# A change to a kernel

A Trainium2 kernel in raw Bass. Each change is traced through the code before it is run; then its result is given, and at the end why.

## The inputs

From the reference program:

~~~python
D_MODEL = 1024
BATCH = 1
SEQ = 512
DEPTH = 2
N_MIXERS = 2
EPS = 1e-6
SSM_EXPAND = 2
SSM_D_INNER = SSM_EXPAND * D_MODEL
SSM_HEAD_DIM = 64
SSM_HEADS = SSM_D_INNER // SSM_HEAD_DIM
SSM_GROUPS = 8
SSM_HEADS_PER_GROUP = SSM_HEADS // SSM_GROUPS
SSM_STATE = 128
SSM_CONV = 4
SSM_CHUNK = 128
SSM_BC_DIM = SSM_GROUPS * SSM_STATE
SSM_CONV_DIM = SSM_D_INNER + 2 * SSM_BC_DIM
SSM_IN_DIM = SSM_D_INNER + SSM_CONV_DIM + SSM_HEADS
ATT_HEAD_DIM = 64
ATT_Q_HEADS = D_MODEL // ATT_HEAD_DIM
ATT_KV_HEADS = 4
ATT_GQA = ATT_Q_HEADS // ATT_KV_HEADS
ATT_WIDTH = ATT_Q_HEADS * ATT_HEAD_DIM
ATT_KV_WIDTH = ATT_KV_HEADS * ATT_HEAD_DIM
ATT_IN_DIM = 2 * ATT_WIDTH + 2 * ATT_KV_WIDTH
WINDOW = 128
ATT_BLOCK = 128
ROPE_THETA = 500000.0
ROPE_DIM = ATT_HEAD_DIM // 4
N_SSM_LAYERS = (DEPTH + 1) // 2
N_ATT_LAYERS = DEPTH // 2
DEPTH_2 = 1
GDN_HEADS = 4
GDN_HEAD_DIM = 128
MLSTM_HEADS = 4
MLSTM_HEAD_DIM = 128
GDN_W = GDN_HEADS * GDN_HEAD_DIM
CONV_WIDTH = 4
GDN_CHUNK = 64
def setup_inputs(seed=0):
    out = dict(first_inputs(seed))
    for name, value in second_inputs(seed + 1).items():
        if name != "x":
            out[name + "_2"] = value
    return out
def setup_inputs(seed=0):
    import zlib
    import numpy as np
    out = dict(_drawn_inputs(seed))
    spreads = {}
    factors = {'att_sinks': 7.412,
     'norm_mix_w_2': 8.0,
     'gdn_norm_w_2': 22.122,
     'mlstm_i_bias_2': 41.374,
     'mlstm_norm_w_2': 64.0,
     'norm_xa_w_2': 22.646,
     'norm_mem_w_2': 22.414,
     'norm_ffn_w_2': 64.0,
     'peer_u_2': 2.676,
     'norm_final_w_2': 32.342}
    for name, (base, spread) in spreads.items():
        noise = np.random.default_rng([zlib.crc32(name.encode()), seed]).standard_normal(out[name].shape)
        drawn = base * np.exp(spread * noise) if base else spread * noise
        out[name] = __import__('jax').numpy.asarray(drawn.astype(out[name].dtype))
    for name, factor in factors.items():
        out[name] = (out[name] * factor).astype(out[name].dtype)
    return out
~~~

## The kernel

This version passes the check below. Parts that the changes do not touch are left out, as marked.

~~~python
from contextlib import ExitStack
import concourse.bass as bass
from concourse import mybir
F32 = mybir.dt.float32
F32R = mybir.dt.float32r
U32 = mybir.dt.uint32
I32 = mybir.dt.int32
ALU = mybir.AluOpType
ACT = mybir.ActivationFunctionType
AX = mybir.AxisListType
P = 128
SEQ = 512
TT = SEQ // P
D = 1024
DT = D // P
EPS = 1e-6
RING = 4
UNIT = 1024
H_AT, PARTS_AT = 122, 154
DI = 2048
HEADS, HD = 32, 64
# ... lines 22 to 24 left out
XS_T, BC_T = DI // P, GROUPS * STATE // P
CM_T = XS_T + 2 * BC_T
QH, KVH, AD = 16, 4, 64
QW, KVW = QH * AD, KVH * AD
# ... lines 29 to 32 left out
GH, GD = 4, 128
MH, MD = 4, 128
MEM = 256
# ... lines 36 to 39 left out
    def __init__(self, eng, sem, start=0):
        self.eng, self.sem, self.n, self.turn = eng, sem, start, None
# ... lines 42 to 51 left out
        self.turn, self.n = (i, per, self.n), 0
    def end_loop(self, count):
        _, per, base = self.turn
        assert self.n == per
        self.turn, self.n = None, base + count * per
class Machine:
    def __init__(self, nc, ctx, ins, out):
        self.nc, self.ins, self.out = nc, ins, out
        self.spent = []
        self.steps_at = {}
        self.unit = 0
        self.streamed = 0
        self.banks = [ctx.enter_context(nc.psum_tensor(f"bank{i}", [P, 512], F32)) for i in range(8)]
# ... lines 65 to 68 left out
        self.w_split = ctx.enter_context(nc.semaphore("w_split"))
        self.w_held = ctx.enter_context(nc.semaphore("w_held"))
        self.w_used = ctx.enter_context(nc.semaphore("w_used"))
        self.split = 0
        self.parts = None
        self.dve_step = ctx.enter_context(nc.semaphore("dve_step"))
# ... lines 75 to 77 left out
        self.ident = sb("ident", [P, P])
# ... lines 79 to 81 left out
        self.after = sb("after", [P, P])
# ... lines 83 to 86 left out
        self.kept = nc.dram_tensor("xa_kept", [2, P, MT * D], F32, kind="Internal").ap()
    def sem(self, scope, name):
        handle = self.nc.alloc_semaphore(name)
        scope.callback(self.spent.append, handle)
        return handle
    def clear_signals(self):
        self.nc.clear_and_free_semaphores(self.spent)
        self.nc.all_engine_barrier()
        self.spent = []
    def open_parts(self, scope):
        self.parts = scope.enter_context(self.nc.sbuf_tensor(f"w_parts_{self.unit}", [P, 2, 2, UNIT], F32R))
    def at(self, kb, name, shape, dtype=F32):
        return self.nc.alloc_sbuf_tensor_at(name, shape, dtype, offset=self.floor + int(kb * 1024))
    def place_parts(self):
        self.parts = self.at(PARTS_AT, f"w_parts_{self.unit}", [P, 2, 2, UNIT], F32R)
    def steps(self, eng, sem):
        return Steps(eng, sem, self.steps_at.get(id(sem), 0))
    def keep(self, steps):
        self.steps_at[id(steps.sem)] = steps.n
# ... lines 106 to 110 left out
    def col(self, name, i=0, n=1):
        at = self.ins["col_at"][name] + i
        return self.cols[:, at:at + n]
def stream_weights(m, sp, n):
# ... lines 115 to 130 left out
def split_weights(m, pool, n):
# ... lines 132 to 134 left out
    def four(i, first, fresh):
        for s in range(RING):
# ... lines 137 to 141 left out
            high, low = (m.parts[:, s % 2, x, :] for x in range(2))
# ... lines 143 to 151 left out
def split_ahead(m, pool, n, parts=None, pause=None):
    for u in range(m.split, m.split + n):
        high, low = ((m.parts if parts is None else parts)[:, u % 2, x, :] for x in range(2))
# ... lines 155 to 161 left out
        pool.tensor_tensor(low, m.ring[:, u % RING, :], high, ALU.subtract).then_inc(m.w_split, 1)
    m.split += n
PASSES = ((0, 0), (0, 1), (1, 0))
def columns_out(m, pe, n, rhs, width, free, free0, banks):
    u0 = m.unit
    m.unit += n
    with pe.Fori(0, n // RING) as i:
        for s in range(RING):
            pe.wait_ge(m.w_split, i * RING + (u0 + s + 1))
            pe.wait_ge(free, i * RING + (free0 + s))
            mm = column(m, pe, s, rhs, banks[s][:, 0:width])
            mm.then_inc(m.w_used, 1)
def column(m, pe, s, rhs, out, ready=None):
    for k in range(DT):
        if ready is not None:
            pe.wait_ge(ready, k + 1)
        for a, b in PASSES:
            mm = pe.matmul(out, m.parts[:, s % 2, a, k * P:(k + 1) * P], rhs[b][:, k, :],
                           start=(k == 0 and (a, b) == PASSES[0]), stop=(k == DT - 1 and (a, b) == PASSES[-1]))
# ... lines 181 to 187 stand in the diff
            m.unit += 1
            pe.wait_ge(m.w_split, u + 1)
            if ready is not None and c == 0:
                pe.wait_ge(ready, 2 * kk + 2)
# ... lines 192 to 197 stand in the diff
                                       m.parts[:, u % 2, b, (k % 2) * 512:(k % 2 + 1) * 512],
                                       start=(k == 0 and (a, b) == PASSES[0]),
                                       stop=(k == kt - 1 and (a, b) == PASSES[-1]), skip_group_check=True)
                if kk == kt // 2 - 1:
                    if t < tiles - 1:
                        mm.then_inc(done, 1)
            mm.then_inc(m.w_used, 1)
            after(c, kk)
def wait_tokens(m, eng, u0, kt, tiles, done, c, t):
    if t < tiles - 1:
        eng.wait_ge(done, (tiles - 1) * c + t + 1)
    else:
        eng.wait_ge(m.w_used, u0 + (c + 1) * kt // 2)
class NormTurn:
    def __init__(self, m, c, name, src, turned, gain, tiles, width, banks, kb, kb_diag):
        self.m, self.src, self.turned = m, src, turned
        self.gain, self.tiles, self.width, self.banks = gain, tiles, width, banks
# ... lines 215 to 217 left out
        sem = lambda n: m.sem(c, f"{name}_{n}")
        self.sums_ready, self.mean_ready, self.rstd_ready, self.diag_ready = sem("sums"), sem("mean"), sem("rstd"), sem("diag")
        self.turned_in_bank, self.high_ready, self.turned_ready = sem("bank"), sem("high"), sem("turned")
# ... lines 221 to 240 left out
    def tensor(self, pe, ks):
        pe.wait_ge(self.diag_ready, self.tiles)
        for k in ks:
            if k >= len(self.banks):
                pe.wait_ge(self.turned_ready, k - len(self.banks) + 1)
            for t in range(self.tiles):
                mm = pe.matmul(self.banks[k % len(self.banks)][:, t * P:(t + 1) * P], self.src[:, t, k * P:(k + 1) * P],
                               self.diag[:, t, :], start=True, stop=True)
            mm.then_inc(self.turned_in_bank, 1)
    def scalar_turned(self, act):
        for k in range(self.width // P):
            act.wait_ge(self.turned_in_bank, k + 1)
            act.activation(self.turned[0][:, k, :], self.banks[k % len(self.banks)][:, 0:self.tiles * P], ACT.Copy,
                           scale=self.gain(k)).then_inc(self.high_ready, 1)
    def vector_turned(self, dve):
        for k in range(self.width // P):
            dve.wait_ge(self.high_ready, k + 1)
            dve.scalar_tensor_tensor(self.turned[1][:, k, :], self.banks[k % len(self.banks)][:, 0:self.tiles * P], self.gain(k),
                                     self.turned[0][:, k, :], ALU.mult, ALU.subtract).then_inc(self.turned_ready, 1)
# ... lines 260 to 264 left out
        self.squared, self.mean_ready, self.ready = (m.sem(c, name + x) for x in ("_squared", "_mean", "_ready"))
# ... lines 266 to 280 left out
    def scalar(self, act):
        act.wait_ge(self.mean_ready, 1)
        act.activation(self.stat[:, 0, :], self.stat[:, 2, :], ACT.Sqrt).then_inc(self.ready, 1)
        act.wait_ge(self.ready, 1)
class RowOf:
    def __init__(self, m, c, name, kb, rms, bank):
        self.m, self.rms, self.bank = m, rms, bank
        self.diag = m.at(kb, name + "_diag", [P, TT, P])
        self.row = m.at(kb + 2, name + "_row", [P, SEQ])
        self.diag_ready, self.done = m.sem(c, name + "_diag"), m.sem(c, name + "_done")
# ... lines 291 to 294 left out
    def tensor(self, pe):
        pe.wait_ge(self.diag_ready, TT)
        for t in range(TT):
            mm = pe.matmul(self.bank[:, t * P:(t + 1) * P], self.m.ones[:, :], self.diag[:, t, :], start=True, stop=True)
        mm.then_inc(self.done, 1)
# ... lines 300 to 302 left out
class Turn:
    def __init__(self, m, c, name, src, h, gain, bank):
        self.m, self.src, self.h, self.gain, self.bank = m, src, h, gain, bank
        self.in_bank, self.high_ready, self.ready = (m.sem(c, name + x) for x in ("_in_bank", "_high", "_ready"))
    def tensor(self, pe, k, t):
        mm = pe.transpose(self.bank(k)[:, t * P:(t + 1) * P], self.src[:, t, k * P:(k + 1) * P], self.m.ident[:, :])
        if t == TT - 1:
            mm.then_inc(self.in_bank, 1)
    def scalar(self, act, k):
        act.wait_ge(self.in_bank, k + 1)
        act.activation(self.h[0][:, k, :], self.bank(k)[:, :], ACT.Copy, scale=self.gain(k)).then_inc(self.high_ready, 1)
    def vector(self, dve, k):
        dve.wait_ge(self.high_ready, k + 1)
        dve.scalar_tensor_tensor(self.h[1][:, k, :], self.bank(k)[:, :], self.gain(k), self.h[0][:, k, :],
                                 ALU.mult, ALU.subtract).then_inc(self.ready, 1)
LOWER, UPPER = 0, 4
GATED_AHEAD = 4
AHEAD = 2
class Out:
    def __init__(self, m, c, name, kt, lhs, lhs_ready, h, gain):
        self.m, self.kt, self.lhs, self.lhs_ready = m, kt, lhs, lhs_ready
        self.out_done, self.added = m.sem(c, name + "_out_done"), m.sem(c, name + "_added")
        self.u0 = m.unit
        self.turn = Turn(m, c, name + "_turn", m.resid, h, gain, self.turn_bank)
    def bank_of(self, ch, t):
        return self.m.banks[(UPPER, LOWER)[ch] + t]
    def wait(self, eng, ch, t):
        wait_tokens(self.m, eng, self.u0, self.kt, TT, self.out_done, ch, t)
class PlainOut(Out):
# ... lines 332 to 340 stand in the diff
                pe.wait_ge(self.added, TT)
# ... lines 342 to 348 stand in the diff
                if t == 0:
                    pe.wait_ge(self.turn.ready, k - 3)
                self.turn.tensor(pe, k, t)
    def vector(self, dve, step):
        for ch in range(2):
            for t in range(TT):
                self.wait(dve, ch, t)
                here = self.m.resid[:, t, ch * 512:(ch + 1) * 512]
                dve.tensor_tensor(here, here, self.bank_of(ch, t)[:, :], ALU.add).then_inc(self.added, 1)
# ... lines 358 to 376 left out
    def __init__(self, m, c, name, kt, lhs, lhs_ready, h, gain, rms, y, junk, kb, post, extra=None):
        super().__init__(m, c, name, kt, lhs, lhs_ready, h, gain)
        self.rms, self.y, self.junk, self.extra = rms, y, junk, extra
# ... lines 380 to 384 left out
        self.gain_loaded, self.squared, self.weighed, self.half_mean, self.root_ready = (
            m.sem(c, name + x) for x in ("_gain_loaded", "_squared", "_weighed", "_half_mean", "_root"))
# ... lines 387 to 390 left out
    def tensor(self, pe, before_bank=nothing, beside=nothing):
        tokens_out(self.m, pe, 2, self.kt, self.lhs, TT, self.out_done, before_bank, self.bank_of, self.lhs_ready, beside)
        for t in range(TT):
            pe.wait_ge(self.added, t + 1)
            for k in range(DT):
                if t == 0 and k >= 4:
                    pe.wait_ge(self.weighed, TT + k - 3)
                self.turn.tensor(pe, k, t)
# ... lines 399 to 454 left out
        block = c.enter_context(nc.Block())
        @block.sync
        def _(sp):
            load_tokens(m, sp, 0)
            sp.dma_start(m.cols[:, :], m.ins["cols"]).then_inc(m.cols_loaded, 16)
# ... lines 460 to 484 left out
        buffers = mamba_out_attention_in(m, z_gate, mem_h)
# ... lines 486 to 522 left out
        self.m, self.width, self.banks = m, width, banks
        self.w = m.at(kb, name + "_w", [P, DT, width])
        self.parts = m.at(kb + 1, name + "_w_parts", [P, 2, DT, width], F32R)
        self.narrow = m.at(kb + 3, name + "_narrow", [P, SEQ])
        self.loaded, self.split, self.done, self.copied = (m.sem(c, f"{name}_{n}") for n in
                                                           ("loaded", "split", "done", "copied"))
    def tensor(self, pe, h):
        wide, turned = self.banks
# ... lines 531 to 541 left out
    def scalar(self, act, dst, rms):
        act.wait_ge(self.done, 1)
        act.activation(self.narrow[0:self.width, :], self.banks[0][0:self.width, :], ACT.Copy).then_inc(self.copied, 1)
        act.wait_ge(self.done, 2)
        for t in range(TT):
            act.activation(dst[:, t, :], self.banks[1][:, t * self.width:(t + 1) * self.width], ACT.Copy, scale=rms.of(t))
def mamba_in(m, z_gate, conved, dt_raw, rows):
    nc, ins = m.nc, m.ins
    ZC = DI // 512
    with ExitStack() as c:
        sem = lambda n: m.sem(c, n)
# ... lines 553 to 556 left out
        rms = RootMean(m, c, "ssm_norm", 110, 1)
        row = RowOf(m, c, "ssm_rstd", 111, rms, m.banks[LOWER + 3])
        turn = Turn(m, c, "ssm_turn", m.resid, h, lambda k: m.col("pre_norm0", k), lambda k: m.banks[UPPER + k % 4])
# ... lines 560 to 564 left out
        block = c.enter_context(nc.Block())
# ... lines 566 to 578 left out
        def _(pool):
            split_weights(m, pool, 4 * ZC + CM_T)
            split_small(pool, raw.w, raw.parts, raw.loaded, raw.split)
# ... lines 582 to 590 left out
            def before_bank(ch, t):
                if ch == 1 and t == 0:
                    pe.wait_ge(turn.ready, DT)
                if ch >= 2:
                    pe.wait_ge(z_read, 4 * (ch - 2) + t + 1)
# ... lines 596 to 604 left out
        def _(dve):
            step = m.steps(dve, m.dve_step)
            for k in range(DT):
                turn.vector(dve, k)
            rms.vector(dve, step)
            row.vector_diag(dve)
            row.vector(dve, step)
            convolve(m, dve, step, CM_T, u1, "ssm_conv_w", "ssm_conv_b", row.row[:, :], acc, silu_done, conv_done)
            m.keep(step)
# ... lines 614 to 932 left out
    nc, ins = m.nc, m.ins
    qk, v, gate = (m.at(33, "att_qk", [P, TT, QW + KVW]), m.at(53, "att_v", [P, TT, KVW]), m.at(57, "att_gate", [P, TT, QW]))
    with ExitStack() as c:
        turned = [m.at(33 + 32 * x, f"ssm_y_{y}", [P, XS_T, SEQ], F32R) for x, y in enumerate(("high", "low"))]
# ... lines 937 to 939 left out
        kt = XS_T
# ... lines 941 to 943 left out
        rms = RootMean(m, c, "att_norm", 97.25, 1)
# ... lines 945 to 950 left out
        block = c.enter_context(nc.Block())
        @block.sync
        def _(sp):
            out.sync(sp)
            stream_weights(m, sp, kt)
            project.sync(sp)
        @block.gpsimd
        def _(pool):
            split_weights(m, pool, kt)
            split_ahead(m, pool, RING, pause=(out.added, TT))
            split_weights(m, pool, project.units - RING)
# ... lines 962 to 969 left out
            def beside(ch, kk):
                if ch == 0 and kk < kt // 2 - TURNED_FIRST // 2:
                    turn_gated(range(2 * kk + TURNED_FIRST, 2 * kk + TURNED_FIRST + 2))
# ... lines 973 to 1006 left out
    def __init__(self, m, c, name, src, turned, tiles, width, banks, gain=None):
        self.gain = gain
        self.m, self.src, self.turned, self.tiles, self.width, self.banks = m, src, turned, tiles, width, banks
        self.turned_in_bank = m.sem(c, name + "_bank")
        self.high_ready = m.sem(c, name + "_high")
        self.turned_ready = m.sem(c, name + "_turned")
# ... lines 1013 to 1018 left out
    def tensor(self, pe, ks):
        for k in ks:
            if k >= len(self.banks):
                pe.wait_ge(self.turned_ready, k - len(self.banks) + 1)
            for t in range(self.tiles):
                mm = pe.transpose(self.banks[k % len(self.banks)][:, t * P:(t + 1) * P], self.src[:, t, k * P:(k + 1) * P],
                                  self.m.ident[:, :])
            mm.then_inc(self.turned_in_bank, 1)
    def scalar_turned(self, act):
        for k in range(self.width // P):
            act.wait_ge(self.turned_in_bank, k + 1)
            act.activation(self.turned[0][:, k, :], self.banks[k % len(self.banks)][:, 0:self.tiles * P], ACT.Copy,
                           scale=self.gain(k) if self.gain else 1.0)\
               .then_inc(self.high_ready, 1)
    def vector_turned(self, dve):
        for k in range(self.width // P):
            dve.wait_ge(self.high_ready, k + 1)
            bank = self.banks[k % len(self.banks)][:, 0:self.tiles * P]
            if self.gain:
                dve.scalar_tensor_tensor(self.turned[1][:, k, :], bank, self.gain(k), self.turned[0][:, k, :],
                                         ALU.mult, ALU.subtract).then_inc(self.turned_ready, 1)
            else:
                dve.tensor_tensor(self.turned[1][:, k, :], bank, self.turned[0][:, k, :], ALU.subtract)\
                   .then_inc(self.turned_ready, 1)
def attention(m, qk, v, gate, mem_h):
    nc = m.nc
    turned = m.at(73, "att_turned", [P, (QW + KVW) // P, SEQ])
# ... lines 1046 to 1050 left out
        sem = lambda n: m.sem(c, n)
        self.m, self.qk, self.v, self.gate, self.h, self.h_ready, self.rms, self.u0 = m, qk, v, gate, h, h_ready, rms, u0
# ... lines 1053 to 1058 left out
        self.done, self.read, self.pos_loaded, self.sin_ready, self.ang_ready = (
            sem("att_in_done"), sem("att_in_read"), sem("att_pos_loaded"), sem("att_sin_ready"), sem("att_ang_ready"))
    def bank_of(self, ch, t):
        return self.m.banks[(UPPER, LOWER)[ch % 2] + t]
# ... lines 1063 to 1066 left out
        def before_bank(ch, t):
            if ch == 0:
                pe.wait_ge(self.h_ready, max(2, t + 1))
            if ch >= 2:
                pe.wait_ge(self.read, TT * (ch - 2) + t + 1)
# ... lines 1072 to 1077 left out
        qk, v, gate = self.qk, self.v, self.gate
        act.wait_ge(self.ang_ready, 1)
        act.activation(self.ang[:, 3:5, :, :], self.ang[:, 1:3, :, :], ACT.Sin).then_inc(self.sin_ready, 1)
        for ch in range(self.CH):
# ... lines 1082 to 1109 left out
        c2 = round((2 * math.pi - c1) * 2.0 ** 19) / 2.0 ** 19
# ... lines 1111 to 1131 left out
def attention_core(m, qk, v, gate, turned, mem_h):
# ... lines 1133 to 1135 left out
    with ExitStack() as c:
        sem = lambda n: m.sem(c, n)
# ... lines 1138 to 1163 left out
        block = c.enter_context(nc.Block())
        @block.sync
        def _(sp):
            sp.dma_start(sinks[:, :], m.row("att_sinks", QH)).then_inc(sink_loaded, 16)
            stream_weights(m, sp, N)
            sp.wait_ge(side_copied, copies_before(max(turn_after)) + 2)
            sp.dma_start(m.kept[0], mem_v[:, :, :].rearrange("p t d -> p (t d)")).then_inc(side_stored, 16)
            sp.wait_ge(side_copied, N + len(turn_after))
            sp.dma_start(m.kept[1], mem_k[:, :, :].rearrange("p k n -> p (k n)")).then_inc(side_stored, 16)
            sp.wait_ge(side_stored, 32)
        @block.gpsimd
        def _(pool):
            pool.memset(mask[:, :], 0.0).then_inc(mask_made, 1)
            pool.wait_ge(mask_made, 1)
            pool.affine_select(out=mask[:, 0:P], in_=mask[:, 0:P], compare_op=ALU.is_gt, fill=1e30, base=0,
                               pattern=[[1, P]], channel_multiplier=-1)
            pool.affine_select(out=mask[:, P:], in_=mask[:, P:], compare_op=ALU.is_ge, fill=1e30, base=0,
                               pattern=[[-1, P]], channel_multiplier=1).then_inc(mask_made, 1)
            split_weights(m, pool, N)
            split_ahead(m, pool, AHEAD)
# ... lines 1184 to 1257 left out
        def _(dve):
            step = m.steps(dve, m.dve_step)
            def least(u):
# ... lines 1261 to 1265 left out
                for b in range(2):
                    bank = m.banks[2 * (u % 2) + b][:, :].rearrange("p (x k) -> p x k", x=2)[:, :, lo:]
                    here = dve.scalar_tensor_tensor(
# ... lines 1269 to 1301 left out
        def _(act):
# ... lines 1303 to 1314 left out
            for u in range(N):
# ... lines 1316 to 1329 left out
                if u in turn_after:
                    half, t = turn_after[u]
                    act.wait_ge(side_turned, 2 * half + t + 1)
                    act.activation(mem_v[:, t, half * 512:(half + 1) * 512], side[:, :], ACT.Copy).then_inc(side_copied, 1)
            turned_copy(N - 1)
MT = MEM // P
HC_T = 3 * GH + 2 * MH
NL = 2 * GH
def hybrid(m, qk, gate):
    nc = m.nc
    with ExitStack() as c:
        sb = lambda n, s, d=F32: c.enter_context(nc.sbuf_tensor(n, s, d))
        conved = sb("hyb_conved", [P, HC_T, SEQ])
        h_gate = sb("hyb_gate", [P, TT, D])
        v_one = sb("hyb_v_one", [P, TT, MH, MD + 1])
        small = sb("hyb_small", [P, TT, 16])
        rows = m.at(121, "hyb_rows", [P, 4, GH])
        attention_out_hybrid_in(m, qk, gate, conved, h_gate, v_one, small, rows)
        mixed = sb("hyb_mixed", [P, TT, GH + MH, GD])
        gates = Gates(m, c, small, rows[:, 2:4, :])
# ... lines 1350 to 1359 stand in the diff
    with ExitStack() as c:
        sem = lambda n: m.sem(c, n)
        parts = [m.at(73 + 16 * x, f"att_turned_{y}", [P, DT, SEQ], F32R) for x, y in enumerate(("high", "low"))]
        h = [m.at(H_AT + 16 * x, f"hyb_h_{y}", [P, DT, SEQ], F32R) for x, y in enumerate(("high", "low"))]
        kt = DT
        turn = PlainTurn(m, c, "att_oturn", att_gate, parts, TT, QW, m.banks[LOWER:LOWER + 4])
        rms = RootMean(m, c, "hyb_norm", 105, 1)
        out = NormedOut(m, c, "att_o", kt, parts, turn.turned_ready, h, lambda k: m.col("norm_mix", k), rms, qk[:, :, 0:D],
# ... lines 1368 to 1371 left out
        done, read, rows_loaded = sem("hyb_in_done"), sem("hyb_in_read"), sem("hyb_rows_loaded")
# ... lines 1373 to 1376 left out
        bank_of = lambda ch, t: m.banks[(UPPER, LOWER)[ch % 2] + t]
        block = c.enter_context(nc.Block())
        @block.sync
        def _(sp):
            out.sync(sp)
            sp.dma_start(raw.w[:, :, :], ins["hyb_w_small"]).then_inc(raw.loaded, 16)
            for n, name in enumerate(("gdn_dt_bias", "gdn_a_log", "mls_i_bias", "mls_f_bias")):
                sp.dma_start(rows[:, n, :], m.row(name, GH)).then_inc(rows_loaded, 16)
            stream_weights(m, sp, kt + CH * DT // 2 + HC_T)
        @block.gpsimd
        def _(pool):
            split_ahead(m, pool, kt - AHEAD)
            split_ahead(m, pool, RING, pause=(out.added, TT))
            split_small(pool, raw.w, raw.parts, raw.loaded, raw.split)
            split_weights(m, pool, CH * DT // 2 + HC_T - RING)
        @block.tensor
        def _(pe):
            turn.tensor(pe, range(4))
            out.tensor(pe, beside=lambda ch, kk: turn.tensor(pe, (2 * kk + 4, 2 * kk + 5)) if ch == 0 and kk < 2 else None)
            def before_bank(ch, t):
                if ch == 0:
                    pe.wait_ge(out.turn.ready, max(2, t + 1))
                if ch >= 2:
                    pe.wait_ge(read, TT * (ch - 2) + t + 1)
# ... lines 1401 to 1409 left out
        def _(dve):
            step = m.steps(dve, m.dve_step)
            turn.vector_turned(dve)
            out.vector(dve, step)
            row.vector_diag(dve)
            dve.memset(v_one[:, :, :, MD:MD + 1], 1.0)
            row.vector(dve, step)
            convolve(m, dve, step, HC_T, u1, "hyb_conv_w", None, row.row[:, :], acc, silu_done, conv_done)
            dve.wait_ge(rows_loaded, 64)
            m.keep(step)
        @block.scalar
        def _(act):
            turn.scalar_turned(act)
            out.scalar(act)
            for ch in range(CH):
                for t in range(TT):
                    wait_tokens(m, act, u0, DT, TT, done, ch, t)
                    bank, rstd = bank_of(ch, t)[:, :], rms.of(t)
# ... lines 1428 to 1440 left out
def delta_net(m, c, conved, mixed, small, gates, rows, norm):
    nc = m.nc
    sb = lambda n, s, d=F32: c.enter_context(nc.sbuf_tensor(n, s, d))
    q_ch, k_ch = conved[:, 0:GH, :], conved[:, GH:2 * GH, :]
    k_tok = sb("gdn_k", [P, TT, GH, GD])
    v_tok = sb("gdn_v", [P, TT, GH, GD])
    k_in = sb("gdn_k_in", [P, TT, GH, GD])
# ... lines 1448 to 1488 left out
        sem = lambda n: m.sem(cb, n)
# ... lines 1490 to 1506 left out
        def bank_of(stage, ch):
            return (ones_side if stage <= SQUARED or stage % 2 else other_side)[ch]
        block = cb.enter_context(nc.Block())
# ... lines 1510 to 1735 left out
        sem = lambda n: m.sem(cb, n)
        w_done, old_done, new_ready, sum_done, new_done, state_ready, out_read = (
            sem("gdn_w_done"), sem("gdn_old_done"), sem("gdn_new_ready"), sem("gdn_state_sum_done"), sem("gdn_new_done"),
            sem("gdn_state_ready"), sem("gdn_out_read"))
        gates.place(W3, far_part)
        block = cb.enter_context(nc.Block())
# ... lines 1742 to 1744 left out
        def _(act):
            for t in range(TT - 1):
                act.wait_ge(out_read, t + 1)
                norm.scalar_squares(act, t, 0)
            gates.scalar_weights(act, m.banks[3])
            act.wait_ge(out_read, TT)
            norm.scalar_squares(act, TT - 1, 0)
# ... lines 1752 to 1805 left out
class Gates:
# ... lines 1807 to 1857 left out
    def vector_turned(self, dve, step, bank_g, bank_b):
        dve.wait_ge(self.pe_p, 2)
        dve.tensor_copy(self.G, bank_g[0:MH, :])
        step(dve.tensor_copy(self.B, bank_b[0:MH, :]))
        dve.sem_inc(self.dve_p, 1)
# ... lines 1863 to 1894 left out
class HeadNorm:
    def __init__(self, m, c, mixed, gate, q_inv):
        sem = lambda n: m.sem(c, "hyb_hnorm_" + n)
        self.m, self.mixed, self.gate, self.q_inv = m, mixed, gate, q_inv
# ... lines 1899 to 1906 stand in the diff
        for h in range(GH):
            src = self.acc[:, t, h, 0:MD] if which else self.mixed[:, t, h, :]
            last = act.activation(self.junk[which][:, t % 2, h, :], src, ACT.Square,
                                  scale=self.den[:, t, 2, h:h + 1] if which else 1.0, accum_out=self.sums[:, which, t, h:h + 1])
        last.then_inc(self.squared, 1)
    def vector_stat(self, dve, step, which, tiles, n):
        dve.wait_ge(self.squared, n)
        st = self.stat[:, :, which, tiles, :].rearrange("p s t h -> p s (t h)")
# ... lines 1915 to 1919 left out
        if which == 0:
            step(dve.reciprocal(st[:, 1, :], st[:, 1, :]))
            dve.tensor_tensor(st[:, 2, :], st[:, 1, :], self.q_inv[:, :], ALU.mult).then_inc(self.mean_ready, 1)
        else:
            dve.reciprocal(st[:, 2, :], st[:, 1, :]).then_inc(self.mean_ready, 1)
# ... lines 1925 to 1928 left out
    def part(self, t, which):
        heads = slice(GH * which, GH * which + GH)
        src = self.acc[:, t, :, 0:MD] if which else self.mixed[:, t, heads, :]
# ... lines 1932 to 1936 left out
    def scalar_scale(self, act, t):
# ... lines 1938 to 1941 left out
        last.then_inc(self.scaled, 1)
    def gpsimd_gate(self, pool, t):
        _, here, gate, _ = self.part(t, 0)
        flat = here.rearrange("p h d -> p (h d)")
        pool.wait_ge(self.scaled, t + 1)
        pool.tensor_tensor(flat, flat, gate, ALU.mult).then_inc(self.gated, 1)
    def gpsimd(self, pool, step, t, n):
        src, here, gate, _ = self.part(t, 1)
        pool.wait_ge(self.mixed_ready, t + 2)
        pool.tensor_tensor(here, src, gate.rearrange("p (h d) -> p h d", h=MH), ALU.mult)
        pool.wait_ge(self.rstd_ready, n)
        step(self.factor_made(pool, t))
        pool.tensor_tensor(here, here, spread(self.factor(t), GD), ALU.mult).then_inc(self.gated, 1)
    def vector_last(self, dve, step, n):
        src, here, gate, rstd = self.part(TT - 1, 1)
        dve.wait_ge(self.rstd_ready, n)
        step(self.factor_made(dve, TT - 1))
# ... lines 1959 to 1966 stand in the diff
    k_end = sb("mls_k_end", [P, TT, MH, MD])
    weights, M_diag = gates.weights, gates.M_diag
    fade = sb("mls_fade", [P, TT, MH, P])
# ... lines 1970 to 1972 left out
    with ExitStack() as cb:
        sem = lambda n: m.sem(cb, n)
        m_done, gap_ready, fade_ready, low_ready, qk_done, p_ready = (sem("mls_m_done"), sem("mls_gap_ready"), sem("mls_fade_ready"),
                                                                    sem("mls_low_ready"), sem("mls_qk_done"), sem("mls_p_ready"))
        kv_done, intra_done, inter_done, inter_read, out_read, state_ready = (
            sem("mls_kv_done"), sem("mls_intra_done"), sem("mls_inter_done"), sem("mls_inter_read"), sem("mls_out_read"),
# ... lines 1979 to 1988 stand in the diff
            def kv(ch):
                for h in range(MH):
                    mm = pe.matmul(two(kv_at[ch] + h // 2)[:, h % 2, :], k_end[:, ch, h, :], v_one[:, ch, h, :],
                                   start=True, stop=True)
                mm.then_inc(kv_done, 1)
            def intra(ch):
                for h in range(MH):
                    mm = pe.matmul(two(intra_at[ch] + h // 2)[:, h % 2, :], fade[:, ch, h, :], v_one[:, ch, h, :],
                                   start=True, stop=True)
                mm.then_inc(intra_done, 1)
# ... lines 1999 to 2003 left out
            for ch in range(TT):
                pe.matmul(m.banks[ch][:, :], m.ones[:, :], M_diag[:, ch, :, :].rearrange("p h n -> p (h n)"),
                          start=True, stop=True).then_inc(m_done, 1)
            for h in range(MH):
                for t in range(TT):
                    mm = pe.transpose(m.banks[4 + h][:, t * P:(t + 1) * P], k_ch[:, h, t * P:(t + 1) * P], m.ident[:, :])
                mm.then_inc(turned, 1)
# ... lines 2011 to 2024 left out
            kv(2)
            pe.wait_ge(state_ready, 2)
# ... lines 2027 to 2037 stand in the diff
                act.wait_ge(m_done, ch + 1)
                for h in range(MH):
                    gap = act.activation(fade[:, ch, h, :], m.banks[ch][:, h * P:(h + 1) * P], ACT.Relu,
                                         bias=gates.minus_g[:, ch * MH + h:ch * MH + h + 1])
                gap.then_inc(gap_ready, 1)
                act.wait_ge(gap_ready, ch + 1)
                act.activation(fade[:, ch, :, :], fade[:, ch, :, :], ACT.Exp, scale=-1.0).then_inc(fade_ready, 1)
            for h in range(MH):
                act.wait_ge(turned, h + 1)
                for t in range(TT):
                    cp = act.activation(k_end[:, t, h, :], m.banks[4 + h][:, t * P:(t + 1) * P], ACT.Copy,
                                        scale=gates.w_end[:, t * MH + h:t * MH + h + 1])
                cp.then_inc(k_ready, 1)
            def weigh(ch):
                act.wait_ge(inter_done, ch)
                for h in range(MH):
                    rd = act.activation(acc[:, ch, h, :], two(inter_at[ch] + h // 2)[:, h % 2, :], ACT.Copy,
                                        scale=weights[:, 0, ch * MH + h:ch * MH + h + 1])
                rd.then_inc(inter_read, 1)
            norm.scalar_rstd(act, 0, slice(0, TT), 1)
            for t in range(TT):
                norm.scalar_scale(act, t)
            weigh(1)
# ... lines 2061 to 2069 stand in the diff
            split_ahead(m, pool, AHEAD)
            for ch in range(TT):
                pool.wait_ge(fade_ready, ch + 1)
                pool.tensor_tensor(fade[:, ch, :, :], fade[:, ch, :, :], again(m.upto[:, :], MH), ALU.mult).then_inc(low_ready, 1)
            for t in range(TT):
# ... lines 2075 to 2080 stand in the diff
            step = m.steps(dve, m.dve_step)
            per_head = lambda n, ch: spread(weights[:, n, ch * MH:(ch + 1) * MH], MD + 1)
            def states(ch):
# ... lines 2084 to 2097 left out
            def chunk(ch):
# ... lines 2099 to 2110 left out
                dve.sem_inc(out_read, 1)
                step(dve.scalar_tensor_tensor(d[:, 0, :], a[:, :, MD], -1.0, a[:, :, MD], ALU.mult, ALU.max))
                step(dve.tensor_tensor(d[:, 1, :], d[:, 0, :], weights[:, 1, mine], ALU.max))
                dve.reciprocal(d[:, 2, :], d[:, 1, :]).then_inc(norm.mixed_ready, 1)
                if ch > 0:
                    norm.vector_stat(dve, step, 1, tile(ch - 1), TT + ch)
            norm.vector_stat(dve, step, 0, slice(0, TT), TT)
# ... lines 2118 to 2120 left out
                dve.scalar_tensor_tensor(fade[:, ch, :, :], m.banks[ch][:, :].rearrange("p (h n) -> p h n", h=MH),
                                         MD ** -0.5, fade[:, ch, :, :], ALU.mult, ALU.mult).then_inc(p_ready, 1)
            states(0)
# ... lines 2124 to 2183 stand in the diff
    m.clear_signals()
    return o_ch
def cross_core(m, q_ch, k_ch, v_tok, o_ch, rms):
# ... lines 2187 to 2193 left out
    with ExitStack() as c:
# ... lines 2195 to 2198 left out
        scale = m.at(37, "xa_scale", [P, 2, TT])
        high_ready = sem("xa_o_high_ready")
        scores_done, max_ready, exp_done, p_ready, turned, turn_read, out_done = (
# ... lines 2202 to 2205 left out
        def _(pool):
            pool.wait_ge(exp_done, N)
            split_ahead(m, pool, AHEAD)
# ... lines 2209 to 2244 left out
        def _(dve):
            step = m.steps(dve, m.dve_step)
            def low(j):
# ... lines 2248 to 2268 left out
        def _(act):
            def high(j):
# ... lines 2271 to 2448 left out
    def scalar(self, act, pair):
        here = slice(2 * pair, 2 * pair + 2)
        act.wait_ge(self.mean_ready, pair + 1)
        act.activation(self.stat[:, 0, here], self.stat[:, 2, here], ACT.Sqrt).then_inc(self.ready, 1)
        act.wait_ge(self.ready, pair + 1)
# ... lines 2454 to 2662 left out
        def _(sp):
            stream_weights(m, sp, DT)
            sp.dma_start(gain[0][:, :], m.row("norm_ffn", D)).then_inc(gain_loaded, 16)
            sp.dma_start(queries.keys[:, :, :], ins["peer_keys"]).then_inc(queries.keys_loaded, 16)
            stream_weights(m, sp, HP)
            sp.wait_ge(queries.scores_done, HP)
            sp.dma_start(gain[1][:, :], m.row("norm_ffn", D)).then_inc(gain_loaded, 16)
            sp.wait_ge(m.w_split, all_units)
            experts.sync(sp)
# ... lines 2672 to 3025 left out
~~~

## The check

Each version is built for the chip and then run in the instruction-level simulator with its race detector on. The run must end, and the outputs must be finite and agree with the reference within bounds. A version can fail by a data race, a semaphore race, a deadlock, NaN or inf, wrong values, a read of memory that it has not written, or a refusal by the build. The simulator fills memory that was never written with NaN and refuses most reads of bytes that still belong to an earlier tile.

## Change 1, to the kernel above

~~~diff
--- before.py
+++ after.py
@@ -181,7 +181,9 @@
     return mm
 def nothing(c, at):
     pass
-def tokens_out(m, pe, chunks, kt, lhs, tiles, done, before_bank, bank_of, ready=None, after=nothing):
+def every_tile(c, kk, t):
+    pass
+def tokens_out(m, pe, chunks, kt, lhs, tiles, done, before_bank, bank_of, ready=None, after=nothing, between=every_tile):
     for c in range(chunks):
         for kk in range(kt // 2):
             u = m.unit
@@ -192,6 +194,7 @@
             for t in range(tiles):
                 if kk == 0:
                     before_bank(c, t)
+                between(c, kk, t)
                 for k in (2 * kk, 2 * kk + 1):
                     for a, b in PASSES:
                         mm = pe.matmul(bank_of(c, t)[:, :], lhs[a][:, k, t * P:(t + 1) * P],
@@ -332,9 +335,11 @@
     def __init__(self, m, c, name, kt, lhs, lhs_ready, h, gain, rms, junk):
         super().__init__(m, c, name, kt, lhs, lhs_ready, h, gain)
         self.rms, self.junk = rms, junk
+    def bank_of(self, ch, t):
+        return self.m.banks[LOWER + t if ch else UPPER + (t + 2) % 4]
     def turn_bank(self, k):
         return self.m.banks[UPPER + k % 4]
-    def tensor(self, pe, before_bank=nothing, beside=nothing):
+    def tensor(self, pe, before_bank=nothing, beside=nothing, between=every_tile):
         def after(ch, kk):
             beside(ch, kk)
             if ch == 1 and kk < 2:
@@ -342,7 +347,7 @@
                 for k in (2 * kk, 2 * kk + 1):
                     for t in range(TT):
                         self.turn.tensor(pe, k, t)
-        tokens_out(self.m, pe, 2, self.kt, self.lhs, TT, self.out_done, before_bank, self.bank_of, self.lhs_ready, after)
+        tokens_out(self.m, pe, 2, self.kt, self.lhs, TT, self.out_done, before_bank, self.bank_of, self.lhs_ready, after, between)
         for t in range(TT):
             pe.wait_ge(self.added, TT + t + 1)
             for k in range(4, DT):
@@ -1350,10 +1355,9 @@
         norm = HeadNorm(m, c, mixed, h_gate, gates.q_inv)
         with ExitStack() as c2:
             delta_net(m, c2, conved, mixed, small, gates, rows[:, 0:2, :], norm)
+        m.clear_signals()
         with ExitStack() as c2:
-            mlstm(m, c2, conved, mixed, v_one, gates, norm)
-        m.clear_signals()
-        buffers = hybrid_out_cross_in(m, mixed, h_gate, conved)
+            buffers = mlstm_out_cross_in(m, c2, conved, mixed, v_one, gates, norm, h_gate)
     return buffers
 def attention_out_hybrid_in(m, qk, att_gate, conved, gate, v_one, small, rows):
     nc, ins = m.nc, m.ins
@@ -1899,8 +1903,8 @@
         sb = lambda n, s: c.enter_context(m.nc.sbuf_tensor("hyb_hnorm_" + n, s, F32))
         self.sums, self.stat = sb("sums", [P, 2, TT, GH]), sb("stat", [P, 3, 2, TT, GH])
         self.junk = m.at(106, "hyb_hnorm_junk0", [P, 2, GH, GD]), m.at(H_AT, "hyb_hnorm_junk1", [P, 2, GH, GD])
-        self.mixed_ready, self.squared, self.mean_ready, self.rstd_ready, self.scaled, self.gated = (
-            sem("mixed"), sem("squared"), sem("mean"), sem("rstd"), sem("scaled"), sem("gated"))
+        self.mixed_ready, self.squared, self.mean_ready, self.rstd_ready, self.scaled, self.gated, self.last_gated = (
+            sem("mixed"), sem("squared"), sem("mean"), sem("rstd"), sem("scaled"), sem("gated"), sem("last_gated"))
     def scalar_squares(self, act, t, which):
         if t >= 2:
             act.wait_ge(self.squared, TT * which + t - 1)
@@ -1959,8 +1963,24 @@
         rstd = self.factor(TT - 1)
         for h in range(MH):
             dve.scalar_tensor_tensor(here[:, h, :], src[:, h, :], rstd[:, h:h + 1], gate[:, h * GD:(h + 1) * GD],
-                                     ALU.mult, ALU.mult)
-def mlstm(m, c, conved, mixed, v_one, gates, norm):
+                                     ALU.mult, ALU.mult).then_inc(self.last_gated, 1)
+class HeadTurn(PlainTurn):
+    def tensor_tile(self, pe, ks, ts):
+        for k in ks:
+            for t in ts:
+                mm = pe.transpose(self.banks[k][:, t * P:(t + 1) * P], self.src[:, t, k * P:(k + 1) * P], self.m.ident[:, :])
+            if ts[-1] == TT - 1:
+                mm.then_inc(self.turned_in_bank, 1)
+    def scalar_tiles(self, act, ks):
+        for k in ks:
+            act.wait_ge(self.turned_in_bank, k + 1)
+            act.activation(self.turned[0][:, k, :], self.banks[k][:, :], ACT.Copy, scale=self.gain(k)).then_inc(self.high_ready, 1)
+    def vector_tiles(self, dve, ks):
+        for k in ks:
+            dve.wait_ge(self.high_ready, k + 1)
+            dve.scalar_tensor_tensor(self.turned[1][:, k, :], self.banks[k][:, :], self.gain(k), self.turned[0][:, k, :],
+                                     ALU.mult, ALU.subtract).then_inc(self.turned_ready, 1)
+def mlstm_out_cross_in(m, c, conved, mixed, v_one, gates, norm, gate):
     nc = m.nc
     sb = lambda n, s, d=F32: c.enter_context(nc.sbuf_tensor(n, s, d))
     q_ch, k_ch = conved[:, 3 * GH:3 * GH + MH, :], conved[:, 3 * GH + MH:, :]
@@ -1979,10 +1999,29 @@
             sem("mls_state_ready"))
         turned, k_ready = sem("mls_turned"), sem("mls_k_ready")
         two = lambda n: m.banks[n][:, 0:2 * (MD + 1)].rearrange("p (h d) -> p h d", h=2)
-        kv_at, intra_at, inter_at = (4, 6, 4), (0, 2, 0, 2), (None, 6, 4, 6)
+        kv_at, intra_at, inter_at = (4, 6, 4), (0, 2, 0, 2), (None, 6, 4, 4)
         norm.acc, norm.den = acc, den
         tile = lambda t: slice(t, t + 1)
+        q_out, k_in, v_tok = m.at(0, "xa_q", [P, DT, SEQ]), m.at(81, "xa_k", [P, DT, MEM]), m.at(56, "xa_v", [P, MT, D])
+        parts = [m.at(16 * x, f"hyb_turned_{y}", [P, DT, SEQ], F32R) for x, y in enumerate(("high", "low"))]
+        xa_h = [m.at(H_AT + 16 * x, f"xa_h_{y}", [P, DT, SEQ], F32R) for x, y in enumerate(("high", "low"))]
+        rms = RootMean(m, cb, "xa_norm", 89, 2)
+        turn = HeadTurn(m, cb, "hyb_hturn", mixed[:, :, :, :].rearrange("p t h d -> p t (h d)"), parts, TT, D,
+                        [m.banks[n] for n in (6, 7, 0, 1, 2, 3, 0, 1)], lambda k: m.col("hyb_gains", k))
+        out = PlainOut(m, cb, "hyb_o", DT, parts, turn.turned_ready, xa_h, lambda k: m.col("norm_xa", k), rms, gate)
+        q_copied, kept_loaded = sem("xa_q_copied"), sem("xa_kept_loaded")
+        u_q = m.unit + DT
         block = cb.enter_context(nc.Block())
+        @block.sync
+        def _(sp):
+            stream_weights(m, sp, 2 * DT)
+            sp.wait_ge(intra_done, TT)
+            sp.dma_start(v_tok[:, :, :].rearrange("p t d -> p (t d)"), m.kept[0]).then_inc(kept_loaded, 16)
+            sp.wait_ge(m_done, TT)
+            sp.wait_ge(inter_read, TT - 1)
+            sp.wait_ge(norm.mixed_ready, TT)
+            sp.dma_start(k_in[:, :, :].rearrange("p k n -> p (k n)"), m.kept[1]).then_inc(kept_loaded, 16)
+            sp.wait_ge(kept_loaded, 32)
         @block.tensor
         def _(pe):
             at = lambda ch: slice(ch * P, (ch + 1) * P)
@@ -2027,11 +2066,39 @@
             inter(1)
             pe.wait_ge(out_read, 1)
             intra(2)
+            pe.wait_ge(norm.gated, TT)
+            pe.wait_ge(inter_read, 1)
+            turn.tensor_tile(pe, (0, 1), range(TT))
             pe.wait_ge(state_ready, 3)
             inter(2)
             pe.wait_ge(out_read, 2)
             intra(3)
+            pe.wait_ge(inter_read, 2)
             inter(3)
+            pe.wait_ge(out_read, 3)
+            turn.tensor_tile(pe, (2, 3), range(TT))
+            def before_bank(ch, t):
+                if ch == 0 and t >= 2:
+                    pe.wait_ge(inter_read, TT - 1)
+            def beside(ch, kk):
+                if (ch, kk) == (0, 0):
+                    pe.wait_ge(norm.gated, 2 * TT - 1)
+                    pe.wait_ge(out_read, TT)
+                    turn.tensor_tile(pe, (4, 5), range(TT - 1))
+                    pe.wait_ge(turn.turned_ready, 4)
+                    turn.tensor_tile(pe, (6, 7), range(TT - 1))
+            def between(ch, kk, t):
+                if (ch, kk, t) == (0, 1, TT - 1):
+                    pe.wait_ge(norm.last_gated, MH)
+                    turn.tensor_tile(pe, (4, 5, 6, 7), (TT - 1,))
+            out.tensor(pe, before_bank, beside, between)
+            for k in range(DT):
+                pe.wait_ge(m.w_split, m.unit + 1)
+                if k >= 4:
+                    pe.wait_ge(q_copied, k - 3)
+                column(m, pe, m.unit % RING, xa_h, m.banks[LOWER + k % 4][:, :], out.turn.ready if k == 0 else None)\
+                    .then_inc(m.w_used, 1)
+                m.unit += 1
         @block.scalar
         def _(act):
             for ch in range(TT):
@@ -2061,9 +2128,16 @@
             for t in range(TT):
                 act.wait_ge(norm.mixed_ready, t + 1)
                 norm.scalar_squares(act, t, 1)
+                if t == 0 or t == 2:
+                    turn.scalar_tiles(act, (t, t + 1))
                 if t + 2 < TT:
                     weigh(t + 2)
                 norm.scalar_rstd(act, 1, tile(t), t + 2)
+            turn.scalar_tiles(act, range(4, DT))
+            out.scalar(act)
+            for k in range(DT):
+                act.wait_ge(m.w_used, u_q + k + 1)
+                act.activation(q_out[:, k, :], m.banks[LOWER + k % 4][:, :], ACT.Copy).then_inc(q_copied, 1)
         @block.gpsimd
         def _(pool):
             step = m.steps(pool, m.pool_step)
@@ -2075,6 +2149,8 @@
                 norm.gpsimd_gate(pool, t)
             for t in range(TT - 1):
                 norm.gpsimd(pool, step, t, t + 2)
+            split_ahead(m, pool, DT - AHEAD)
+            split_weights(m, pool, DT)
             m.keep(step)
         @block.vector
         def _(dve):
@@ -2124,60 +2200,17 @@
             states(1)
             chunk(0)
             states(2)
-            for ch in range(1, TT):
-                chunk(ch)
+            chunk(1)
+            turn.vector_tiles(dve, (0, 1))
+            chunk(2)
+            chunk(3)
+            turn.vector_tiles(dve, (2, 3))
             norm.vector_stat(dve, step, 1, tile(TT - 1), 2 * TT)
             norm.vector_last(dve, step, TT + 1)
-            m.keep(step)
-def hybrid_out_cross_in(m, mixed, gate, conved):
-    nc, ins = m.nc, m.ins
-    q_ch, k_ch, v_tok = m.at(0, "xa_q", [P, DT, SEQ]), m.at(81, "xa_k", [P, DT, MEM]), m.at(56, "xa_v", [P, MT, D])
-    with ExitStack() as c:
-        sem = lambda n: m.sem(c, n)
-        turned = [m.at(90 + 16 * x, f"hyb_turned_{y}", [P, DT, SEQ], F32R) for x, y in enumerate(("high", "low"))]
-        h = [m.at(H_AT + 16 * x, f"xa_h_{y}", [P, DT, SEQ], F32R) for x, y in enumerate(("high", "low"))]
-        rms = RootMean(m, c, "xa_norm", 89, 2)
-        turn = PlainTurn(m, c, "hyb_hturn", mixed[:, :, :, :].rearrange("p t h d -> p t (h d)"), turned, TT, D,
-                         m.banks[LOWER:LOWER + 4], lambda k: m.col("hyb_gains", k))
-        out = PlainOut(m, c, "hyb_o", DT, turned, turn.turned_ready, h, lambda k: m.col("norm_xa", k), rms, gate)
-        q_copied, kept_loaded = sem("xa_q_copied"), sem("xa_kept_loaded")
-        u_q = m.unit + DT
-        block = c.enter_context(nc.Block())
-        @block.sync
-        def _(sp):
-            sp.dma_start(v_tok[:, :, :].rearrange("p t d -> p (t d)"), m.kept[0]).then_inc(kept_loaded, 16)
-            sp.dma_start(k_ch[:, :, :].rearrange("p k n -> p (k n)"), m.kept[1]).then_inc(kept_loaded, 16)
-            stream_weights(m, sp, 2 * DT)
-            sp.wait_ge(kept_loaded, 32)
-        @block.gpsimd
-        def _(pool):
-            split_ahead(m, pool, DT - AHEAD)
-            split_weights(m, pool, DT)
-        @block.tensor
-        def _(pe):
-            turn.tensor(pe, range(4))
-            out.tensor(pe, beside=lambda ch, kk: turn.tensor(pe, (2 * kk + 4, 2 * kk + 5)) if ch == 0 and kk < 2 else None)
-            for k in range(DT):
-                pe.wait_ge(m.w_split, m.unit + 1)
-                if k >= 4:
-                    pe.wait_ge(q_copied, k - 3)
-                column(m, pe, m.unit % RING, h, m.banks[LOWER + k % 4][:, :], out.turn.ready if k == 0 else None)\
-                    .then_inc(m.w_used, 1)
-                m.unit += 1
-        @block.vector
-        def _(dve):
-            step = m.steps(dve, m.dve_step)
-            turn.vector_turned(dve)
+            turn.vector_tiles(dve, range(4, DT))
             out.vector(dve, step)
             m.keep(step)
-        @block.scalar
-        def _(act):
-            turn.scalar_turned(act)
-            out.scalar(act)
-            for k in range(DT):
-                act.wait_ge(m.w_used, u_q + k + 1)
-                act.activation(q_ch[:, k, :], m.banks[LOWER + k % 4][:, :], ACT.Copy).then_inc(q_copied, 1)
-    return q_ch, k_ch, v_tok, rms
+    return q_out, k_in, v_tok, rms
 def cross_attention(m, q_ch, k_ch, v_tok, rms):
     o_ch = [m.at(90 + 16 * x, f"xa_o_{y}", [P, DT, SEQ], F32R) for x, y in enumerate(("high", "low"))]
     cross_core(m, q_ch, k_ch, v_tok, o_ch, rms)
~~~

### Trace

1. The hunks, in order.
   - `every_tile` and a `between` hook are added to `tokens_out`, called before each tile's matmuls.
   - `PlainOut.bank_of` now gives chunk 0 the banks 6, 7, 4, 5 and chunk 1 the banks 0 to 3. `tensor` passes `between`.
   - `hybrid` calls `m.clear_signals()` before the mLSTM instead of after it, and one function replaces two.
   - `HeadNorm` gains `last_gated`, incremented on each of four instructions of `vector_last`.
   - `HeadTurn` adds per-tile transposes and copies.
   - The merged function places `xa_q` at 0, `xa_k` at 81, `xa_v` at 56, `hyb_turned` at 0 and 16, and `xa_h` at 122. `inter_at[3]` moves from bank 6 to 4. A sync program is added.
   - The PE, ACT, Pool and DVE programs append the output projection and the q columns. The old second block is removed.

2. Does the early clear hit a live semaphore? `spent` receives a handle only when its scope closes. `norm` and `gates` hang on the outer `c`, still open, so `gated`, `squared` and `rstd_ready` keep their counts. The delta-net semaphores are closed by then. The mLSTM ones now wait for a later clear, a dozen or so more live at once.

3. PE program, banks before the projection. `inter(1)` fills 6 and 7; `wait_ge(inter_read, 1)` follows, then `tensor_tile((0, 1), range(TT))` writes 6 and 7. Source heads 0 and 1 of `mixed` are complete by `wait_ge(norm.gated, TT)`. `inter(2)` uses 4 and 5 after `state_ready` 3, which covers the `kv(2)` reads. `intra(3)` uses 2 and 3 after `out_read` 2. `inter(3)` uses 4 and 5 after `inter_read` 2. Tiles (2, 3) go to banks 0 and 1 after `out_read` 3, when chunk 2 has left them. Each reuse has its wait.

4. PE, chunk 0, kk = 0. `wait_ge(ready, 2)` means DVE finished `turned` k = 0 and 1; DVE itself follows `high_ready`, so ACT's reads of 6 and 7 are over too. t = 0 and 1 then write 6 and 7. t = 2 and 3 write 4 and 5 behind `inter_read >= 3`, and `weigh(1)`, `weigh(2)`, `weigh(3)` give exactly 3.

   After kk = 0, `gated >= 7` is 4 gates plus 3 Pool products. `out_read >= 4` frees banks 2 and 3 for k = 4, 5. `turned_ready >= 4` frees banks 0 and 1 for k = 6, 7. `range(TT - 1)[-1]` is 2, so no increment happens there. At (0, 1, 3) `last_gated >= 4` is met by four increments, and `(TT - 1,)` makes `turned_in_bank` reach 5 to 8, each after all its tiles.

5. Can the transposes spoil open accumulations? The open groups sit in 6, 7, 4, 5 and the transposes in 0 to 3. The PSUM page of the Trainium skill says a start clears bits over the bank it writes, and data elsewhere in the bank stays. Columns 0 to 383 written earlier in banks 0 to 3 therefore survive the t = 3 transpose.

6. Chunk 1 writes 0 to 3. Are the turn reads done? kk = 3 of chunk 0 waits `turned_ready >= 8`, so all eight were read. The residual turn in chunk 1 writes 4 to 7 after `added >= 4`, when DVE has read all chunk 0 banks in any order. The q columns write 0 to 3 after the loop waits up to `added` 8, and k >= 4 waits `q_copied`.

7. Is there a cycle? ACT at t = 0: `mixed_ready` 1, squares (`squared` 5), `scalar_tiles((0, 1))` needing PE's tiles, which need `gated` 4 and `inter_read` 1, both issued before this loop. Then `weigh(2)` needs `inter(2)`, which needs `states(2)` on DVE, before `chunk(1)`.
   - DVE `chunk(1)` needs `squared` 5 and `inter_read` 1, both given. It gives `out_read` 2, so PE does `intra(3)` and `inter(3)`, then ACT's `weigh(3)` at t = 1 finishes.
   - DVE `vector_tiles((0, 1))` needs `high_ready` 2, from ACT t = 0. `chunk(2)` gives `out_read` 3 and `mixed_ready` 3; PE tiles (2, 3) follow and ACT t = 2 copies them.
   - `chunk(3)` needs `inter_read` 3 and `squared` 7, which ACT emits before its t = 2 copies. The stat of tile 2 gives ACT its `mean_ready`. ACT t = 3 squares, DVE takes `high_ready` 4, then the last stat, then `vector_last`.
   - ACT `scalar_tiles(range(4, DT))` comes after `scalar_rstd` of tile 3, so PE's wait on `last_gated` resolves first.
   The order closes without a cycle.

8. Pool and weights. PE's units u0 and u0 + 1 are split by `split_ahead(m, pool, AHEAD)` at the start. u0 + 2 onwards comes after `norm.gpsimd`, whose last trip needs `mixed_ready` 4 and `rstd_ready` 4, neither waiting on kk = 2. Totals are 2 + 6 + 8 splits against 8 projection units and 8 q units. `u_q = m.unit + DT` is taken before the PE trace, as is `out.u0`. The body of `stream_weights` is left out, but its count of 16 is unchanged.

9. SBUF, the new `parts`. `conved` is [P, 20, 512], 40 KiB, first in the stack and taken to start at 0. High k occupies 0 to 16 KiB, low 16 to 32. The mLSTM q channels 12 to 15 lie at 24 to 32 KiB, exactly low k = 4 to 7. Could DVE overwrite q while PE reads it? Low k = 4 follows `turned_in_bank` 5, after `inter(3)` in PE order; the skill's PSUM page states that matmuls complete in program order. Channels 0 to 11 are delta-net data, dead after its block. The k channels at 32 KiB are untouched.

10. `xa_q` at 0 covers high `parts`. ACT writes it after `w_used >= u_q + 1`, so every projection matmul has finished. `xa_h` at 122 covers `junk1`; its first write follows the residual turn, which follows `last_gated` and so the last squares. `gate` as junk is written after the adds, later than every gating read in `gated` 7 and `last_gated` 4.

11. `xa_v` at 56 KiB meets `v_one` (8256 bytes from 56 KiB). `intra_done >= 4` follows every `kv` and `intra`. `xa_k` at 81 to 89 KiB is tighter. After `mixed` the stack stands near 80.3 KiB, so `Gates`, and perhaps `norm.sums` and `norm.stat`, fall in it. The printed waits `m_done`, `inter_read` and `mixed_ready` do not cover the last statistic, which DVE and ACT still compute after `mixed_ready` 4. Is that a race?

12. The sync queue issues this DMA after `stream_weights(m, sp, 2 * DT)`. The ring holds 4 units, so the last load of 16 needs a split of a late unit, and `parts` holds 2, so that split needs units used well past u0 + 1. Those follow `last_gated >= 4`, hence all statistics. The suspicion closes by that chain as far as the ring allows; its lines are unseen.

13. Other users of `PlainOut` would see permuted chunk 0 banks. `vector` reads through the same `bank_of`, so data agree. Of other callers, only one with its own `before_bank` per tile could break, and none is printed.

14. Operands: DVE takes one PSUM input in `vector_tiles`, Pool gets none, and the new DMAs touch SBUF and DRAM only. DVE's `step` continues in one object with one `keep`.

15. No printed line yields a fault. The riskiest new access is the `xa_k` load over `Gates` storage, closed by the weight stream ahead of it together with `last_gated`. Residual risk lies in unseen layout and in any other callers of `bank_of`. The forecast is a pass.

Verdict before the run: it passes the check (chance of passing: 77 in 100).

### Result

The version passed the check.

## Why change 1 passed

A near version failed with a data race:

~~~text
RaceCondition: Single-core race (core 0)
READ(hyb_mixed) without proper synchronization with prior op WRITE(hyb_mixed) which is DVE instruction #968, but this READ is only synchronized with DVE instructions through #967.
[cut]
~~~

From that version to this one:

~~~diff
--- before.py
+++ after.py
@@ -2090,5 +2090,5 @@
             def between(ch, kk, t):
                 if (ch, kk, t) == (0, 1, TT - 1):
-                    pe.wait_ge(norm.last_gated, 1)
+                    pe.wait_ge(norm.last_gated, MH)
                     turn.tensor_tile(pe, (4, 5, 6, 7), (TT - 1,))
             out.tensor(pe, before_bank, beside, between)
~~~

The easiest place to break is the last tile of heads 4 to 7 of `mixed`. `vector_last` writes them in four DVE instructions, one per `h` in `range(MH)`, each ending in `.then_inc(self.last_gated, 1)`. The PE then transposes them with `turn.tensor_tile(pe, (4, 5, 6, 7), (TT - 1,))`, where k = 4 + h reads what instruction h wrote. `pe.wait_ge(norm.last_gated, MH)` waits for 4, so all four writes are complete.

The near version waited for 1, which covers only the h = 0 write. The message says a READ of `hyb_mixed` is synchronized with DVE only through #967, while #968 is a WRITE of it. Likely #967 is the h = 0 write, #968 the h = 1 write, and the reader the k = 5 transpose; the message names no reader.

The deciding rule is that a wait on a semaphore value does not by itself cover what the incrementing engine does after the increments it counts. The code gives the count, and the message shows the missing order. The overview page adds that engines run in parallel and synchronize only through semaphores. The earlier tiles have their own count: `norm.gated, 2 * TT - 1` is 7, four gates plus three Pool products. What the near version would do on a chip was not run; the pass settles nothing there either.

The trace in hindsight. The forecast was right. Step 4 decided it: "`last_gated >= 4` is met by four increments" is the count that the near version lacked. It shows that the wait can be reached, but does not spell out that each increment stands for one head read by k = 4 to 7, and step 15 ranked the `xa_k` load as riskier instead.



Step 9 rested on the guess that `conved` starts at 0. Steps 3, 7, 11 and 12 rested partly on left-out lines: `states`, `chunk`, the layout of `Gates`, and the bodies of the weight stream and split. Step 13 left unseen whether `PlainOut` has other callers. The pass reports no race or deadlock from any of these doubts in this run, but proves none of the unseen lines.

To carry over. When a reader on another engine is moved close behind a loop that increments once per instruction, check that its wait equals the increments of every instruction whose output it reads, not merely the first.
